# A change to a kernel

A Trainium2 kernel in Tile. Each change is traced through the code before it is run; then its result is given, and at the end why.

## The inputs

From the reference program:

~~~python
D_MODEL = 1024
BATCH = 1
SEQ = 512
DEPTH = 2
D_FF = 2816
FFN_RESIDUAL_SCALE = 0.5
EPS = 1e-6
BLOCK_Q = 128
A_WIDTH = 512
A_CONV = 3
B_WIDTH = 512
B_CONV = 31
C_HEADS = 4
C_QK_DIM = 64
C_V_DIM = 2 * C_QK_DIM
C_QK_WIDTH = C_HEADS * 2 * C_QK_DIM
C_V_WIDTH = C_HEADS * C_V_DIM
D_HEADS = 8
D_HEAD_DIM = 64
D_WIDTH = D_HEADS * D_HEAD_DIM
N_BRANCHES = 4
IN_SPLITS = (A_WIDTH, A_WIDTH, A_WIDTH,
             2 * B_WIDTH,
             C_QK_WIDTH, C_QK_WIDTH, C_V_WIDTH,
             D_WIDTH, D_WIDTH, D_WIDTH, D_HEADS,
             N_BRANCHES * D_MODEL)
IN_WIDTH = sum(IN_SPLITS)
kernel_name = 'hybrid_parallel_mixer_block'
_drawn_inputs = setup_inputs
def setup_inputs(seed: int = 0) -> dict:
    key = jax.random.key(seed)
    ks = jax.random.split(key, 40)
    it = iter(range(40))
    def nk():
        return ks[next(it)]
    def w(shape, fan_in):
        return jax.random.normal(nk(), shape, jnp.float32) * (fan_in ** -0.5)
    def gain(shape):
        return 1.0 + 0.05 * jax.random.normal(nk(), shape, jnp.float32)
    def small(shape, scale=0.02, offset=0.0):
        return offset + scale * jax.random.normal(nk(), shape, jnp.float32)
    L = DEPTH
    return {
        'x': jax.random.normal(nk(), (BATCH, SEQ, D_MODEL), jnp.float32),
        'ffn1_pre_g': gain((L, D_MODEL)),
        'ffn1_post_g': gain((L, D_MODEL)),
        'ffn1_w_gate': w((L, D_MODEL, D_FF), D_MODEL),
        'ffn1_w_up': w((L, D_MODEL, D_FF), D_MODEL),
        'ffn1_w_down': w((L, D_FF, D_MODEL), D_FF),
        'mix_pre_g': gain((L, D_MODEL)),
        'mix_post_g': gain((L, D_MODEL)),
        'w_in': w((L, D_MODEL, IN_WIDTH), D_MODEL),
        'a_conv_w': w((L, A_CONV, A_WIDTH), A_CONV),
        'a_w_out': w((L, A_WIDTH, D_MODEL), A_WIDTH),
        'b_conv_w': w((L, B_CONV, B_WIDTH), B_CONV),
        'b_conv_b': small((L, B_WIDTH)),
        'b_ln_g': gain((L, B_WIDTH)),
        'b_ln_b': small((L, B_WIDTH)),
        'b_w_out': w((L, B_WIDTH, D_MODEL), B_WIDTH),
        'c_lam_q1': small((L, C_QK_DIM), 0.1),
        'c_lam_k1': small((L, C_QK_DIM), 0.1),
        'c_lam_q2': small((L, C_QK_DIM), 0.1),
        'c_lam_k2': small((L, C_QK_DIM), 0.1),
        'c_subln_g': gain((L, C_V_DIM)),
        'c_w_out': w((L, C_V_WIDTH, D_MODEL), C_V_WIDTH),
        'd_forget_b': small((L, D_HEADS), 0.5, 3.0),
        'd_w_out': w((L, D_WIDTH, D_MODEL), D_WIDTH),
        'w_o': w((L, D_MODEL, D_MODEL), D_MODEL),
        'ffn2_pre_g': gain((L, D_MODEL)),
        'ffn2_post_g': gain((L, D_MODEL)),
        'ffn2_w_gate': w((L, D_MODEL, D_FF), D_MODEL),
        'ffn2_w_up': w((L, D_MODEL, D_FF), D_MODEL),
        'ffn2_w_down': w((L, D_FF, D_MODEL), D_FF),
    }
def setup_inputs(seed=0):
    import zlib
    import numpy as np
    out = dict(_drawn_inputs(seed))
    spreads = {}
    factors = {'b_conv_b': 3.007, 'b_ln_b': 5.868, 'c_lam_k2': 24.035}
    for name, (base, spread) in spreads.items():
        noise = np.random.default_rng([zlib.crc32(name.encode()), seed]).standard_normal(out[name].shape)
        drawn = base * np.exp(spread * noise) if base else spread * noise
        out[name] = __import__('jax').numpy.asarray(drawn.astype(out[name].dtype))
    for name, factor in factors.items():
        out[name] = (out[name] * factor).astype(out[name].dtype)
    return out
~~~

## The kernel

This version passes the check below.

~~~python
import math
from contextlib import ExitStack
import numpy as np
import concourse.bass as bass
import concourse.tile as tile
from concourse import mybir
F32 = mybir.dt.float32
F32R = mybir.dt.float32r
BF16 = mybir.dt.bfloat16
AF = mybir.ActivationFunctionType
ALU = mybir.AluOpType
P = 128
T = 512
D = 1024
DEPTH = 2
F = 2816
KD = D // P
KF = F // P
NQ = T // P
A_CONV, B_CONV = 3, 31
EPS = 1e-6
BIG = 1.0e30
OFF_AB, OFF_AC, OFF_AX, OFF_BA, OFF_BG = 0, 512, 1024, 1536, 2048
OFF_CQ, OFF_CK, OFF_CV = 2560, 3072, 3584
OFF_DQ, OFF_DK, OFF_DV, OFF_DF, OFF_G = 4096, 4608, 5120, 5632, 5640
CB = 8
NBLK = DEPTH * (2 * 3 * KD * KF + 800)
H = T // 2
HALVES = (slice(0, H), slice(H, T))
AHEAD = 3
CUT = {1: (3, 10), 3: (3, 10)}
_VECS = ("ffn1_pre_g", "ffn1_post_g", "mix_pre_g", "mix_post_g", "ffn2_pre_g", "ffn2_post_g",
         "a_conv_w", "b_conv_w", "b_conv_b", "b_ln_g", "b_ln_b", "c_subln_g")
_VCOLS = {"a_conv_w": 12, "b_conv_w": 124, "b_conv_b": 4, "b_ln_g": 4, "b_ln_b": 4, "c_subln_g": 1}
_VOFF = {}
_n = 0
for _v in _VECS:
    _VOFF[_v] = _n
    _n += _VCOLS.get(_v, 8)
VL = _n
NCOLS = DEPTH * VL
def build(tc, ws, xT, vecs, wdf, lamv, fb, consts, outT):
    nc = tc.nc
    order = []
    with ExitStack() as ctx:
        cp = ctx.enter_context(tc.tile_pool(name="cp", bufs=1))
        sp = ctx.enter_context(tc.tile_pool(name="sp", bufs=69))
        rawp = ctx.enter_context(tc.tile_pool(name="rawp", bufs=3))
        wp = ctx.enter_context(tc.tile_pool(name="wp", bufs=4))
        mp = ctx.enter_context(tc.tile_pool(name="mp", bufs=4))
        pp = ctx.enter_context(tc.tile_pool(name="pp", bufs=8, space=bass.MemoryType.PSUM))
        dp = ctx.enter_context(tc.tile_pool(name="dp", bufs=1, space=bass.MemoryType.DRAM))
        V, S, G, PE = nc.vector, nc.scalar, nc.gpsimd, nc.tensor
        cnt = [0]
        def nm(s):
            cnt[0] += 1
            return f"{s}{cnt[0]}"
        def slot(dt=F32, s="s"):
            return sp.tile([P, T], dt, tag="s", name=nm(s))
        def ps(s="p"):
            return pp.tile([P, T], F32, tag="p", name=nm(s))
        def small(n, s="m"):
            return mp.tile([P, n], F32, tag=f"m{n}", name=nm(s))
        cur = [None, None]
        ready = {}
        def load(c):
            raw = rawp.tile([P, CB * P], F32, tag="raw", name=nm("raw"))
            nc.sync.dma_start(out=raw, in_=ws[c])
            wh = wp.tile([P, CB * P], F32R, tag="wh", name=nm("wh"))
            wl = wp.tile([P, CB * P], F32R, tag="wl", name=nm("wl"))
            S.copy(out=wh, in_=raw)
            V.tensor_sub(out=wl, in0=raw, in1=wh.bitcast(F32))
            ready[c] = wh, wl
        def block(desc):
            i = len(order)
            order.append(desc)
            if i % CB == 0:
                c = i // CB
                for n in range(c, min(c + AHEAD + 1, NBLK // CB)):
                    if n not in ready:
                        load(n)
                cur[:] = ready[c]
            j = (i % CB) * P
            return cur[0][:, j:j + P], cur[1][:, j:j + P]
        late, spare = [], []
        def settle():
            while late:
                late.pop(0)()
        def cover(n=3):
            settle()
            for _ in range(min(n, len(spare))):
                spare.pop(0)()
        def mm3(out, w, x, first, last):
            PE.matmul(out=out, lhsT=w[0], rhs=x[0], start=first, stop=False)
            PE.matmul(out=out, lhsT=w[0], rhs=x[1], start=False, stop=False)
            PE.matmul(out=out, lhsT=w[1], rhs=x[0], start=False, stop=last)
        def group(descs, xs):
            out = ps()
            n = len(descs)
            for k, d in enumerate(descs):
                mm3(out, block(d), xs[k], k == 0, k == n - 1)
            cover()
            return out
        def lo_of(lo, src, hi, scale=None):
            if scale is None:
                V.tensor_sub(out=lo, in0=src, in1=hi.bitcast(F32))
            else:
                V.scalar_tensor_tensor(out=lo, in0=src, scalar=scale, in1=hi.bitcast(F32),
                                       op0=ALU.mult, op1=ALU.subtract)
        def hi_of(hi, src, scale=None):
            if scale is None:
                S.copy(out=hi, in_=src)
            else:
                S.activation(out=hi, in_=src, func=AF.Copy, scale=scale)
        def split(src, scale=None, s="x"):
            hi, lo = slot(F32R, s + "h"), slot(F32R, s + "l")
            hi_of(hi, src, scale)
            late.append(lambda: lo_of(lo, src, hi, scale))
            return hi, lo
        def colsum(col, acc, c):
            for i in range((c.stop - c.start) // P):
                PE.matmul(out=col[:, i:i + 1], lhsT=acc[:, c.start + i * P:c.start + (i + 1) * P], rhs=ones[:, 0:1],
                          start=True, stop=True)
        def rstd(col, width, factor=1.0):
            n = col.shape[1]
            var, r = small(n, "var"), small(n, "r")
            f2 = factor * factor
            V.tensor_scalar(out=var, in0=col, scalar1=1.0 / (width * f2), scalar2=EPS / f2, op0=ALU.mult, op1=ALU.add)
            G.tensor_tensor(out=r, in0=var, in1=mhalf[:, 0:n], op=ALU.pow)
            return r
        def diagonals(r):
            dg = slot(F32, "dg")
            for i in range(r.shape[1]):
                V.tensor_scalar(out=dg[:, i * P:(i + 1) * P], in0=ident, scalar1=r[:, i:i + 1], scalar2=None,
                                op0=ALU.mult)
            return dg
        def spread(out, dg, n):
            for i in range(n):
                PE.matmul(out=out[:, i * P:(i + 1) * P], lhsT=ones, rhs=dg[:, i * P:(i + 1) * P],
                          start=True, stop=True)
        def rows_of(acc, width):
            col = ps("col")
            colsum(col[:, 0:4], acc, slice(0, T))
            r = rstd(col[:, 0:4], width)
            box = [r]
            late.append(lambda: box.append(diagonals(r)))
            return box
        def square_into(acc, src):
            sq = slot(F32, "sq")
            S.activation(out=sq, in_=src, func=AF.Square)
            if acc is None:
                return sq
            V.tensor_add(out=acc, in0=acc, in1=sq)
            return acc
        def boundary(post, pre, first):
            xs = []
            def new_x(k, c):
                if len(xs) <= k:
                    xs.append((slot(F32R, "xh"), slot(F32R, "xl")))
                g = vcol(pre[0], pre[1], k)
                hi_of(xs[k][0][:, c], hT[k][:, c], g)
                return lambda: lo_of(xs[k][1][:, c], hT[k][:, c], xs[k][0][:, c], g)
            pf, blk = [], []
            def outer(k, c):
                if not pf:
                    pf.extend(ps("pf") for _ in range(4))
                if len(blk) <= k:
                    blk.append([block(first[f][k]) for f in range(4)])
                x = (xs[k][0][:, c], xs[k][1][:, c])
                for f in range(4):
                    mm3(pf[f][:, c], blk[k][f], x, k == 0, k == KD - 1)
            if post is None:
                c = slice(0, T)
                for k in range(KD):
                    new_x(k, c)()
                for k in range(KD):
                    outer(k, c)
            else:
                gname, l, factor, groups, ys, nt = post
                fg, acc = [slot(F32, "fg") for _ in range(KD)], None
                n = len(groups[-1])
                for m in range(KD - nt):
                    p = group(groups[m], ys)
                    acc = square_into(acc, p)
                    S.activation(out=fg[m], in_=p, func=AF.Copy, scale=vcol(gname, l, m))
                settle()
                hold, pl = [], {}
                def last(a, b, h):
                    c = HALVES[h]
                    for i in range(a, b):
                        m, k = KD - nt + i // n, i % n
                        if len(hold) <= i:
                            hold.append(block(groups[m][k]))
                        if k == 0:
                            if nt == 1 or h == 0:
                                pl[m, h] = ps("pl")
                            else:
                                pl[m, h] = pl[m, 0]
                        mm3(pl[m, h][:, c], hold[i], (ys[k][0][:, c], ys[k][1][:, c]), k == 0, k == n - 1)
                        if k == n - 1:
                            sq = slot(F32, "sq")
                            S.activation(out=sq[:, c], in_=pl[m, h][:, c], func=AF.Square)
                            V.tensor_add(out=acc[:, c], in0=acc[:, c], in1=sq[:, c])
                            S.activation(out=fg[m][:, c], in_=pl[m, h][:, c], func=AF.Copy, scale=vcol(gname, l, m))
                pend = []
                def update(rp, k, h):
                    c = HALVES[h]
                    V.tensor_mul(out=fg[k][:, c], in0=rp[:, :H], in1=fg[k][:, c])
                    V.tensor_add(out=hT[k][:, c], in0=hT[k][:, c], in1=fg[k][:, c])
                    if pre is None:
                        (nc.sync, nc.scalar)[k % 2].dma_start(out=outT[k * P:(k + 1) * P, c], in_=hT[k][:, c])
                        return
                    lo = new_x(k, c)
                    if pend:
                        pend.pop()()
                    pend.append(lo)
                last(0, nt * n, 0)
                cut1, cut2 = CUT[nt]
                last(0, cut1, 1)
                st = ps("st")
                colsum(st[:, H:H + 2], acc, HALVES[0])
                dg = diagonals(rstd(st[:, H:H + 2], D, factor))
                last(cut1, cut2, 1)
                spread(st, dg, 2)
                for k in range(4):
                    update(st, k, 0)
                last(cut2, nt * n, 1)
                for k in range(4, 6):
                    update(st, k, 0)
                if pre is not None:
                    outer(0, HALVES[0])
                st2 = ps("st")
                colsum(st2[:, H:H + 2], acc, HALVES[1])
                dg = diagonals(rstd(st2[:, H:H + 2], D, factor))
                for k in range(6, KD):
                    update(st, k, 0)
                if pre is not None:
                    for k in range(1, 4):
                        outer(k, HALVES[0])
                spread(st2, dg, 2)
                for k in range(KD):
                    update(st2, k, 1)
                    if k == 0 and pre is not None:
                        for j in range(4, KD):
                            outer(j, HALVES[0])
                if pre is None:
                    return None
                pend.pop()()
                for k in range(KD):
                    outer(k, HALVES[1])
            acc = None
            for k in range(KD):
                acc = square_into(acc, hT[k])
            pf.append(group(first[4], xs))
            box = rows_of(acc, D)
            pf.append(group(first[5], xs))
            st = ps("st")
            spread(st, box[1], NQ)
            rc = box[0]
            rb = slot(F32, "rb")
            S.copy(out=rb, in_=st)
            return xs, rc, rb, pf
        def ffn_first(l, n):
            return [[(f"ffn{n}_w_{w}", l, k, f * P) for k in range(KD)] for f in range(3) for w in ("gate", "up")]
        def ffn(l, n, entry):
            xs, rc, rb, pf = entry
            gs = []
            def gate(pg):
                x = slot()
                V.tensor_mul(out=x, in0=pg, in1=rb)
                S.activation(out=x, in_=x, func=AF.Silu)
                return x
            def up(pu, x):
                u = slot()
                V.tensor_mul(out=u, in0=pu, in1=rb)
                V.tensor_mul(out=u, in0=u, in1=x)
                gs.append(split(u, s="g"))
            for f in range(3):
                x = gate(pf[2 * f])
                up(pf[2 * f + 1], x)
            for f in range(3, KF):
                x = gate(group([(f"ffn{n}_w_gate", l, k, f * P) for k in range(KD)], xs))
                up(group([(f"ffn{n}_w_up", l, k, f * P) for k in range(KD)], xs), x)
            settle()
            groups = [[(f"ffn{n}_w_down", l, k, m * P) for k in range(KF)] for m in range(KD)]
            return f"ffn{n}_post_g", l, 0.5, groups, gs, 1
        def cols(l, c0):
            return [("w_in", l, k, c0) for k in range(KD)]
        def mix_first(l):
            return [cols(l, o + P * j) for j in range(3) for o in (OFF_BA, OFF_BG)]
        def mixer(l, entry):
            lam_init = 0.8 - 0.6 * math.exp(-0.3 * l)
            xs, rc, rb, pf = entry
            def proj(c0):
                return group(cols(l, c0), xs)
            def conv(y, acc, wname, width, j):
                def tap(i):
                    s = width - 1 - i
                    V.scalar_tensor_tensor(out=acc[:, s:], in0=y[:, :T - s], scalar=vcol(wname, l, i * 4 + j),
                                           in1=acc[:, s:], op0=ALU.mult, op1=ALU.add)
                return [lambda i=i: tap(i) for i in range(width - 2, -1, -1)]
            lm = small(4, "lm")
            lam_in = slot()
            nc.scalar.dma_start(out=lam_in[:, :256], in_=lamv[:, l * 256:(l + 1) * 256])
            for i in range(2):
                o = 128 * i
                V.tensor_tensor_reduce(out=lam_in[:, 256 + o:320 + o], in0=lam_in[:, o:o + 64],
                                       in1=lam_in[:, o + 64:o + 128], op0=ALU.mult, op1=ALU.add,
                                       scale=1.0, scalar=0.0, accum_out=lm[:, i:i + 1])
            S.activation(out=lm[:, 0:2], in_=lm[:, 0:2], func=AF.Exp)
            nlam = keep(1, "nlam")
            V.tensor_sub(out=nlam, in0=lm[:, 1:2], in1=lm[:, 0:1])
            V.tensor_scalar(out=nlam, in0=nlam, scalar1=-lam_init, scalar2=None, op0=ALU.add)
            subg = keep(1, "subg")
            V.tensor_scalar(out=subg, in0=vcol("c_subln_g", l, 0), scalar1=1.0 - lam_init, scalar2=None, op0=ALU.mult)
            yc = []
            def b_in(j, pa, pg):
                a, g = slot(F32, "ba"), slot()
                V.tensor_mul(out=g, in0=pg, in1=rb)
                S.activation(out=g, in_=g, func=AF.Tanh, scale=0.5)
                V.scalar_tensor_tensor(out=a, in0=pa, scalar=0.5, in1=rb, op0=ALU.mult, op1=ALU.mult)
                acc = slot(F32, "yc")
                def rest():
                    V.scalar_tensor_tensor(out=a, in0=g, scalar=1.0, in1=a, op0=ALU.add, op1=ALU.mult)
                    V.tensor_scalar(out=acc, in0=a, scalar1=vcol("b_conv_w", l, (B_CONV - 1) * 4 + j),
                                    scalar2=vcol("b_conv_b", l, j), op0=ALU.mult, op1=ALU.add)
                    spare.extend(conv(a, acc, "b_conv_w", B_CONV, j))
                late.append(rest)
                yc.append(acc)
            for j in range(3):
                b_in(j, pf[2 * j], pf[2 * j + 1])
            b_in(3, proj(OFF_BA + 3 * P), proj(OFF_BG + 3 * P))
            ya = []
            for j in range(4):
                c, x = slot(), slot()
                V.tensor_mul(out=c, in0=proj(OFF_AC + P * j), in1=rb)
                V.tensor_mul(out=x, in0=proj(OFF_AX + P * j), in1=rb)
                V.tensor_mul(out=c, in0=c, in1=x)
                acc = slot(F32, "za")
                V.tensor_scalar(out=acc, in0=c, scalar1=vcol("a_conv_w", l, (A_CONV - 1) * 4 + j), scalar2=None,
                                op0=ALU.mult)
                for tap in conv(c, acc, "a_conv_w", A_CONV, j):
                    tap()
                b = slot()
                V.tensor_mul(out=b, in0=proj(OFF_AB + P * j), in1=rb)
                V.tensor_mul(out=b, in0=b, in1=acc)
                ya.append(split(b, s="ya"))
            def values(c0, halfway=None):
                pv = [ps("pv") for _ in range(NQ)]
                for k in range(KD):
                    for j in range(4):
                        block(("w_in", l, k, c0 + P * j))
                    b0 = (len(order) - 4) % CB * P
                    wh, wl = cur[0][:, b0:b0 + T], cur[1][:, b0:b0 + T]
                    for t in range(NQ):
                        xh, xl = xs[k][0][:, t * P:(t + 1) * P], xs[k][1][:, t * P:(t + 1) * P]
                        PE.matmul(out=pv[t], lhsT=xh, rhs=wh, start=k == 0, stop=False)
                        PE.matmul(out=pv[t], lhsT=xh, rhs=wl, start=False, stop=False)
                        PE.matmul(out=pv[t], lhsT=xl, rhs=wh, start=False, stop=k == KD - 1)
                    if k % 2 == 1:
                        cover()
                return [split(pv[t], scale=rc[:, t:t + 1], s="v") for t in range(NQ)]
            def q_of(c0):
                q = slot()
                V.scalar_tensor_tensor(out=q, in0=proj(c0), scalar=-0.125, in1=rb, op0=ALU.mult, op1=ALU.mult)
                return split(q, s="q")
            def k_of(c0):
                k = slot()
                V.tensor_mul(out=k, in0=proj(c0), in1=rb)
                return split(k, s="k")
            def scores(q, k, m, i, masked):
                p = ps("sc")
                n = max(2, i + 1) * P
                r = slice(64 * m, 64 * m + 64)
                c = slice(i * P, (i + 1) * P)
                PE.matmul(out=p[:, :n], lhsT=q[0][r, c], rhs=k[0][r, :n], start=True, stop=False)
                PE.matmul(out=p[:, :n], lhsT=q[0][r, c], rhs=k[1][r, :n], start=False, stop=False)
                PE.matmul(out=p[:, :n], lhsT=q[1][r, c], rhs=k[0][r, :n], start=False, stop=not masked)
                if masked:
                    PE.matmul(out=p[:, c], lhsT=identb, rhs=maskb, start=False, stop=True)
                return p
            def triangle(dt, s):
                a, b, c = slot(dt, s), slot(dt, s), slot(dt, s)
                return [c[:, :P], b[:, :2 * P], c[:, P:], a]
            def exponentials(p, e, bias, sums):
                mx = small(1, "mx")
                n = e.shape[1]
                V.tensor_tensor_reduce(out=e, in0=p[:, :n], in1=bias, op0=ALU.add, op1=ALU.min, scale=1.0,
                                       scalar=3.0e38, accum_out=mx)
                S.activation(out=e, in_=e, func=AF.Exp, scale=-1.0, bias=mx, accum_out=sums)
            def transposed(rows):
                hi, lo = triangle(F32R, "ph"), triangle(F32R, "pl")
                out = []
                for j in range(NQ):
                    p = ps("pt")
                    for i in range(j, NQ):
                        PE.transpose(out=p[:, (i - j) * P:(i - j + 1) * P], in_=rows[i][:, j * P:(j + 1) * P],
                                     identity=ident)
                    n = NQ - 1 - j
                    hi_of(hi[n], p[:, :(n + 1) * P])
                    lo_of(lo[n], p[:, :(n + 1) * P], hi[n])
                    out.append((hi[n], lo[n]))
                return out
            def weigh(pt, v, c):
                p = ps("o")
                for j in range(NQ):
                    vh, vl = v[j][0][:, c:c + P], v[j][1][:, c:c + P]
                    o = p[:, j * P:]
                    PE.matmul(out=o, lhsT=vh, rhs=pt[j][0], start=j == 0, stop=False)
                    PE.matmul(out=o, lhsT=vh, rhs=pt[j][1], start=False, stop=False)
                    PE.matmul(out=o, lhsT=vl, rhs=pt[j][0], start=False, stop=j == NQ - 1)
                return p
            merged = [None] * KD
            gates = {}
            def gate(br, m):
                p = proj(OFF_G + br * D + m * P)
                g = slot()
                V.tensor_mul(out=g, in0=p, in1=rb)
                S.activation(out=g, in_=g, func=AF.Tanh, scale=0.5)
                gates[br, m] = g
            def merge(br, m, ys):
                wname = ("a_w_out", "b_w_out", "c_w_out", "d_w_out")[br]
                g = gates.pop((br, m))
                py = group([(wname, l, k, m * P) for k in range(4)], ys)
                V.scalar_tensor_tensor(out=g, in0=g, scalar=1.0, in1=py, op0=ALU.add, op1=ALU.mult)
                if br == 0:
                    merged[m] = g
                else:
                    V.tensor_add(out=merged[m], in0=merged[m], in1=g)
            vc = values(OFF_CV)
            q, k = q_of(OFF_CQ), k_of(OFF_CK)
            gate(0, 0)
            oc = []
            for hd in range(4):
                settle()
                bias = slot(F32, "bias")
                S.mul(out=bias, in_=dist, mul=2.0 ** (-2 * (hd + 1)))
                es = [triangle(F32, "e0"), triangle(F32, "e1")]
                sums = [small(2, "sums") for _ in range(NQ)]
                def combine(i):
                    V.reciprocal(out=sums[i], in_=sums[i])
                    V.tensor_mul(out=sums[i][:, 1:2], in0=sums[i][:, 1:2], in1=nlam)
                    V.tensor_scalar(out=es[1][i], in0=es[1][i], scalar1=sums[i][:, 1:2], scalar2=None, op0=ALU.mult)
                    V.scalar_tensor_tensor(out=es[0][i], in0=es[0][i], scalar=sums[i][:, 0:1], in1=es[1][i],
                                           op0=ALU.mult, op1=ALU.add)
                for i in range(NQ):
                    for m in range(2):
                        exponentials(scores(q, k, m, i, False), es[m][i], bias[:, (NQ - 1 - i) * P:],
                                     sums[i][:, m:m + 1])
                    if i:
                        combine(i - 1)
                late.append(lambda: combine(NQ - 1))
                if hd < 3:
                    q, k = q_of(OFF_CQ + P * (hd + 1)), k_of(OFF_CK + P * (hd + 1))
                else:
                    q, k = q_of(OFF_DQ), k_of(OFF_DK)
                pt = transposed(es[0])
                merge(0, 2 * hd, ya)
                gate(0, 2 * hd + 1)
                p = weigh(pt, vc, P * hd)
                o = slot(F32, "o")
                S.copy(out=o, in_=p)
                acc = square_into(None, p)
                merge(0, 2 * hd + 1, ya)
                box = rows_of(acc, P)
                gate(0, 2 * hd + 2) if hd < 3 else gate(2, 0)
                st = ps("st")
                spread(st, box[1], NQ)
                V.tensor_mul(out=o, in0=st, in1=o)
                oc.append(split(o, scale=subg, s="oc"))
            pd = ps("df")
            w8 = mp.tile([P, KD * 8], F32, tag="w8", bufs=1, name=nm("w8"))
            nc.scalar.dma_start(out=w8, in_=wdf[l])
            w8h = mp.tile([P, KD * 8], F32R, tag="w8h", bufs=1, name=nm("w8h"))
            w8l = mp.tile([P, KD * 8], F32R, tag="w8l", bufs=1, name=nm("w8l"))
            hi_of(w8h, w8)
            lo_of(w8l, w8, w8h)
            for j in range(KD):
                mm3(pd[0:8, :], (w8h[:, 8 * j:8 * j + 8], w8l[:, 8 * j:8 * j + 8]), xs[j], j == 0, j == KD - 1)
            z, e, one8 = slot(), slot(), slot()
            V.memset(one8[0:8], 1.0)
            V.tensor_mul(out=z[0:8], in0=pd[0:8], in1=rb[0:8])
            V.tensor_scalar(out=z[0:8], in0=z[0:8], scalar1=fbt[:, l:l + 1], scalar2=None, op0=ALU.add)
            S.activation(out=e[0:8], in_=z[0:8], func=AF.Abs)
            S.activation(out=e[0:8], in_=e[0:8], func=AF.Exp, scale=-1.0)
            S.activation(out=e[0:8], in_=e[0:8], func=AF.Ln, bias=1.0)
            V.tensor_scalar(out=z[0:8], in0=z[0:8], scalar1=0.0, scalar2=None, op0=ALU.min)
            V.tensor_sub(out=z[0:8], in0=z[0:8], in1=e[0:8])
            V.tensor_tensor_scan(out=e[0:8], data0=one8[0:8], data1=z[0:8], initial=0.0, op0=ALU.mult, op1=ALU.add)
            cum = dp.tile([8, T], F32, name=nm("cum"))
            nc.scalar.dma_start(out=cum, in_=e[0:8])
            vd = values(OFF_DV)
            gate(2, 1)
            def b_norm():
                while spare:
                    spare.pop(0)()
                tot = slot()
                V.tensor_add(out=tot, in0=yc[0], in1=yc[1])
                V.tensor_add(out=tot, in0=tot, in1=yc[2])
                V.tensor_add(out=tot, in0=tot, in1=yc[3])
                yield
                mu = ps("mu")
                PE.matmul(out=mu, lhsT=onesm, rhs=tot, start=True, stop=True)
                acc = None
                for j in range(4):
                    V.tensor_sub(out=yc[j], in0=yc[j], in1=mu)
                    acc = square_into(acc, yc[j])
                yield
                box = rows_of(acc, 512)
                yield
                st = ps("st")
                spread(st, box[1], NQ)
                ts = []
                for j in range(4):
                    V.tensor_mul(out=yc[j], in0=st, in1=yc[j])
                    V.tensor_scalar(out=yc[j], in0=yc[j], scalar1=vcol("b_ln_g", l, j), scalar2=vcol("b_ln_b", l, j),
                                    op0=ALU.mult, op1=ALU.add)
                    ts.append(slot())
                    S.activation(out=ts[j], in_=yc[j], func=AF.Tanh, scale=0.5)
                yield
                for j in range(4):
                    V.scalar_tensor_tensor(out=yc[j], in0=ts[j], scalar=1.0, in1=yc[j], op0=ALU.add, op1=ALU.mult)
                yield
            od, steps = [], b_norm()
            for pr in range(4):
                settle()
                o = slot(F32, "od")
                nxt = [None, None]
                for m in range(2):
                    bias = slot(F32, "cb")
                    nc.scalar.dma_start(out=bias, in_=cum[2 * pr + m:2 * pr + m + 1, :].broadcast_to([P, T]))
                    e = triangle(F32, "e")
                    sums = [small(1, "sums") for _ in range(NQ)]
                    def scale_rows(i):
                        V.reciprocal(out=sums[i], in_=sums[i])
                        V.tensor_scalar(out=e[i], in0=e[i], scalar1=sums[i], scalar2=None, op0=ALU.mult)
                    for i in range(NQ):
                        exponentials(scores(q, k, m, i, True), e[i], bias[:, :(i + 1) * P], sums[i])
                        if i:
                            scale_rows(i - 1)
                    late.append(lambda: scale_rows(NQ - 1))
                    if pr < 3:
                        nxt[m] = (q_of, k_of)[m]((OFF_DQ, OFF_DK)[m] + P * (pr + 1))
                    else:
                        gate(1, m)
                    pt = transposed(e)
                    u = 2 * pr + m
                    if u > 1:
                        next(steps, None)
                    if u + 2 < KD:
                        gate(2, u + 2)
                    else:
                        gate(1, u - 4)
                    p = weigh(pt, vd, P * pr)
                    S.copy(out=o[64 * m:64 * m + 64], in_=p[64 * m:64 * m + 64])
                    merge(2, u, oc)
                if pr < 3:
                    q, k = nxt
                od.append(o)
            yb = [split(y, scale=0.5, s="yb") for y in yc]
            for m in range(KD):
                if (1, m) not in gates:
                    gate(1, m)
                settle()
                merge(1, m, yb)
            yd = [split(o, s="yd") for o in od]
            for m in range(KD):
                gate(3, m)
                settle()
                merge(3, m, yd)
                merged[m] = split(merged[m], scale=0.5, s="mg")
            settle()
            return "mix_post_g", l, 1.0, [[("w_o", l, k, m * P) for k in range(KD)] for m in range(KD)], merged, 3
        vec = cp.tile([P, NCOLS], F32, name="vec")
        nc.scalar.dma_start(out=vec, in_=vecs)
        hT = [cp.tile([P, T], F32, name=f"h{k}") for k in range(KD)]
        for k in range(KD):
            (nc.sync, nc.scalar)[k % 2].dma_start(out=hT[k], in_=xT[k * P:(k + 1) * P, :])
        cst = cp.tile([P, 2 * P + T], F32, name="cst")
        nc.scalar.dma_start(out=cst, in_=consts)
        ident, maskf, dist = cst[:, 0:P], cst[:, P:2 * P], cst[:, 2 * P:]
        fbt = cp.tile([8, DEPTH], F32, name="fbt")
        nc.scalar.dma_start(out=fbt, in_=fb)
        identb = cp.tile([P, P], BF16, name="identb")
        V.tensor_copy(out=identb, in_=ident)
        maskb = cp.tile([P, P], BF16, name="maskb")
        V.tensor_copy(out=maskb, in_=maskf)
        ones = cp.tile([P, P], F32, name="ones")
        V.memset(ones, 1.0)
        onesm = cp.tile([P, P], F32, name="onesm")
        V.memset(onesm, 1.0 / 512)
        mhalf = cp.tile([P, 4], F32, name="mhalf")
        V.memset(mhalf, -0.5)
        def keep(n, s):
            return cp.tile([P, n], F32, name=nm(s))
        def vcol(name, l, j):
            c = l * VL + _VOFF[name] + j
            return vec[:, c:c + 1]
        post = None
        for l in range(DEPTH):
            post = ffn(l, 1, boundary(post, ("ffn1_pre_g", l), ffn_first(l, 1)))
            post = mixer(l, boundary(post, ("mix_pre_g", l), mix_first(l)))
            post = ffn(l, 2, boundary(post, ("ffn2_pre_g", l), ffn_first(l, 2)))
        boundary(post, None, None)
    return order
def _pack(inputs):
    cols = []
    for l in range(DEPTH):
        for n in _VECS:
            cols.append(np.asarray(inputs[n])[l].reshape(-1, P))
    vecs = np.ascontiguousarray(np.concatenate(cols, 0).T)
    wdf = np.ascontiguousarray(
        np.asarray(inputs["w_in"])[:, :, OFF_DF:OFF_DF + 8].reshape(DEPTH, KD, P, 8).transpose(0, 2, 1, 3)
        .reshape(DEPTH, P, KD * 8))
    lam = np.stack([np.asarray(inputs[n]) for n in ("c_lam_q1", "c_lam_k1", "c_lam_q2", "c_lam_k2")], 1).reshape(-1)
    lamv = np.ascontiguousarray(np.broadcast_to(lam, (P, lam.size)))
    fb = np.ascontiguousarray(np.asarray(inputs["d_forget_b"]).T)
    q, c = np.arange(P)[:, None], np.arange(T)[None, :] - (T - P)
    dist = np.where(c <= q, q - c, BIG * 256).astype(np.float32)
    mask = np.where(np.arange(P)[None, :] > q, BIG, 0.0).astype(np.float32)
    consts = np.concatenate([np.eye(P, dtype=np.float32), mask, dist], 1)
    xT = np.ascontiguousarray(np.asarray(inputs["x"])[0].T)
    return {"xT": xT, "vecs": vecs, "wdf": wdf, "lamv": lamv, "fb": fb, "consts": consts}
def _stream(inputs, order):
    W = {n: np.asarray(inputs[n]) for n in {d[0] for d in order}}
    ws = np.empty((NBLK // CB, P, CB * P), np.float32)
    for i, (n, l, k, c) in enumerate(order):
        ws[i // CB, :, (i % CB) * P:(i % CB + 1) * P] = W[n][l, k * P:(k + 1) * P, c:c + P]
    return ws
def kernel(**inputs):
    import concourse.bacc as bacc
    from concourse.bass_utils import run_bass_kernel_spmd
    arrays = _pack(inputs)
    nc = bacc.Bacc("TRN2", target_bir_lowering=False, num_devices=1)
    shapes = {n: a.shape for n, a in arrays.items()} | {"ws": (NBLK // CB, P, CB * P)}
    aps = {n: nc.dram_tensor(n, list(s), F32, kind="ExternalInput").ap() for n, s in shapes.items()}
    outT = nc.dram_tensor("outT", [D, T], F32, kind="ExternalOutput").ap()
    with tile.TileContext(nc) as tc:
        order = build(tc, outT=outT, **aps)
    assert len(order) == NBLK
    arrays["ws"] = _stream(inputs, order)
    r = run_bass_kernel_spmd(nc, [arrays], core_ids=[0])
    return np.ascontiguousarray(r.results[0]["outT"].T)[None]
~~~

## The check

Each version is built for the chip and then run in the instruction-level simulator with its race detector on. The run must end, and the outputs must be finite and agree with the reference within bounds. A version can fail by a data race, a semaphore race, a deadlock, NaN or inf, wrong values, a read of memory that it has not written, or a refusal by the build. The simulator fills memory that was never written with NaN and refuses most reads of bytes that still belong to an earlier tile. Tile gives a tile its slot at its first write; tiles of one tag take their slots in the order in which the code first writes them, while other ready work may be reordered; a deadlock over slots is found when the kernel is built. The race detector takes semaphore waits and drains, with what follows from them, as order. Queue order serves between TensorE's matmuls and transposes, except in the row-tile case below; on another engine it does not order a compute instruction's write after an earlier compute instruction's read, whatever the distance. It also counts as data races, when nothing orders them, two engines on one PSUM bank and 32-partition quadrant, reads included; two matmuls from different row tiles of one tiling mode into one bank and quadrant; and two Pool instructions in which different Q7 cores both read or both write the same 16 partitions, the cores being counted from each operand's start partition. A wait on an engine's compute instruction covers its earlier compute instructions. Most reads of SBUF or PSUM bytes last written under another tensor's name are refused, padding included.

## Change 1, to the kernel above

~~~diff
--- before.py
+++ after.py
@@ -27,6 +27,7 @@
 NBLK = DEPTH * (2 * 3 * KD * KF + 800)
 H = T // 2
 HALVES = (slice(0, H), slice(H, T))
+LANES = (slice(0, 64), slice(64, P))
 AHEAD = 3
 CUT = {1: (3, 10), 3: (3, 10)}
 _VECS = ("ffn1_pre_g", "ffn1_post_g", "mix_pre_g", "mix_post_g", "ffn2_pre_g", "ffn2_post_g",
@@ -345,7 +346,7 @@
                 V.tensor_mul(out=b, in0=proj(OFF_AB + P * j), in1=rb)
                 V.tensor_mul(out=b, in0=b, in1=acc)
                 ya.append(split(b, s="ya"))
-            def values(c0, halfway=None):
+            def values(c0):
                 pv = [ps("pv") for _ in range(NQ)]
                 for k in range(KD):
                     for j in range(4):
@@ -359,28 +360,51 @@
                         PE.matmul(out=pv[t], lhsT=xl, rhs=wh, start=False, stop=k == KD - 1)
                     if k % 2 == 1:
                         cover()
-                return [split(pv[t], scale=rc[:, t:t + 1], s="v") for t in range(NQ)]
+                return pv
+            def paired(p, scale):
+                out = []
+                for g in range(2):
+                    src = p[:, g * H:(g + 1) * H].rearrange("p (a m d) -> p a m d", a=2, m=2)
+                    v = slot(F32R, "v2")
+                    w = v.rearrange("p (a f d) -> p a f d", a=2, f=4)
+                    hi, lo = w[:, :, 0::3, :], w[:, :, 1:3, :]
+                    hi_of(hi, src, scale)
+                    late.append(lambda lo=lo, src=src, hi=hi: lo_of(lo, src, hi, scale))
+                    out.append(v)
+                return out
             def q_of(c0):
                 q = slot()
                 V.scalar_tensor_tensor(out=q, in0=proj(c0), scalar=-0.125, in1=rb, op0=ALU.mult, op1=ALU.mult)
-                return split(q, s="q")
+                hi, lo = [slot(F32R, "qh"), slot(F32R, "qh")], slot(F32R, "ql")
+                for m in range(2):
+                    hi_of(hi[m][LANES[m]], q[LANES[m]])
+                for m in range(2):
+                    hi_of(hi[m][LANES[1 - m]], q[LANES[m]])
+                late.extend(lambda m=m: lo_of(lo[LANES[m]], q[LANES[m]], hi[m][LANES[m]]) for m in range(2))
+                return hi, lo
             def k_of(c0):
                 k = slot()
                 V.tensor_mul(out=k, in0=proj(c0), in1=rb)
-                return split(k, s="k")
+                hl = [slot(F32R, "k"), slot(F32R, "k")]
+                for m in range(2):
+                    hi_of(hl[m][LANES[m]], k[LANES[m]])
+                late.extend(lambda m=m: lo_of(hl[m][LANES[1 - m]], k[LANES[m]], hl[m][LANES[m]]) for m in range(2))
+                return hl
             def scores(q, k, m, i, masked):
                 p = ps("sc")
                 n = max(2, i + 1) * P
-                r = slice(64 * m, 64 * m + 64)
+                r = LANES[m]
                 c = slice(i * P, (i + 1) * P)
-                PE.matmul(out=p[:, :n], lhsT=q[0][r, c], rhs=k[0][r, :n], start=True, stop=False)
-                PE.matmul(out=p[:, :n], lhsT=q[0][r, c], rhs=k[1][r, :n], start=False, stop=False)
-                PE.matmul(out=p[:, :n], lhsT=q[1][r, c], rhs=k[0][r, :n], start=False, stop=not masked)
+                PE.matmul(out=p[:, :n], lhsT=q[0][m][:, c], rhs=k[m][:, :n], start=True, stop=False)
+                PE.matmul(out=p[:, :n], lhsT=q[1][r, c], rhs=k[m][r, :n], start=False, stop=not masked)
                 if masked:
                     PE.matmul(out=p[:, c], lhsT=identb, rhs=maskb, start=False, stop=True)
                 return p
-            def triangle(dt, s):
+            def triangle(dt, s, padded=False):
                 a, b, c = slot(dt, s), slot(dt, s), slot(dt, s)
+                if padded:
+                    G.tensor_copy(out=b[:, 2 * P:3 * P], in_=zeros[:, :P])
+                    return [b[:, 2 * P:], b[:, :2 * P], c[:, :3 * P], a]
                 return [c[:, :P], b[:, :2 * P], c[:, P:], a]
             def exponentials(p, e, bias, sums):
                 mx = small(1, "mx")
@@ -389,26 +413,27 @@
                                        scalar=3.0e38, accum_out=mx)
                 S.activation(out=e, in_=e, func=AF.Exp, scale=-1.0, bias=mx, accum_out=sums)
             def transposed(rows):
-                hi, lo = triangle(F32R, "ph"), triangle(F32R, "pl")
+                hi, lo = triangle(F32R, "ph", True), triangle(F32R, "pl", True)
                 out = []
                 for j in range(NQ):
                     p = ps("pt")
                     for i in range(j, NQ):
                         PE.transpose(out=p[:, (i - j) * P:(i - j + 1) * P], in_=rows[i][:, j * P:(j + 1) * P],
                                      identity=ident)
-                    n = NQ - 1 - j
-                    hi_of(hi[n], p[:, :(n + 1) * P])
-                    lo_of(lo[n], p[:, :(n + 1) * P], hi[n])
-                    out.append((hi[n], lo[n]))
+                    n = (NQ - j) * P
+                    h, o = hi[NQ - 1 - j], lo[NQ - 1 - j]
+                    w = h.shape[1]
+                    hi_of(h[:, w - n:], p[:, :n])
+                    lo_of(o[:, w - n:], p[:, :n], h[:, w - n:])
+                    out.append((h, o))
                 return out
-            def weigh(pt, v, c):
+            def weigh(pt, v):
                 p = ps("o")
                 for j in range(NQ):
-                    vh, vl = v[j][0][:, c:c + P], v[j][1][:, c:c + P]
-                    o = p[:, j * P:]
-                    PE.matmul(out=o, lhsT=vh, rhs=pt[j][0], start=j == 0, stop=False)
-                    PE.matmul(out=o, lhsT=vh, rhs=pt[j][1], start=False, stop=False)
-                    PE.matmul(out=o, lhsT=vl, rhs=pt[j][0], start=False, stop=j == NQ - 1)
+                    o = p[:, T - pt[j][0].shape[1]:]
+                    for i, (x, h) in enumerate(v[j]):
+                        PE.matmul(out=o, lhsT=x, rhs=pt[j][h], start=j == 0 and i == 0,
+                                  stop=j == NQ - 1 and i == len(v[j]) - 1)
                 return p
             merged = [None] * KD
             gates = {}
@@ -427,7 +452,7 @@
                     merged[m] = g
                 else:
                     V.tensor_add(out=merged[m], in0=merged[m], in1=g)
-            vc = values(OFF_CV)
+            vc = [split(p, scale=rc[:, t:t + 1], s="v") for t, p in enumerate(values(OFF_CV))]
             q, k = q_of(OFF_CQ), k_of(OFF_CK)
             gate(0, 0)
             oc = []
@@ -457,7 +482,8 @@
                 pt = transposed(es[0])
                 merge(0, 2 * hd, ya)
                 gate(0, 2 * hd + 1)
-                p = weigh(pt, vc, P * hd)
+                c = slice(P * hd, P * (hd + 1))
+                p = weigh(pt, [((v[0][:, c], 0), (v[0][:, c], 1), (v[1][:, c], 0)) for v in vc])
                 o = slot(F32, "o")
                 S.copy(out=o, in_=p)
                 acc = square_into(None, p)
@@ -471,15 +497,22 @@
             pd = ps("df")
             w8 = mp.tile([P, KD * 8], F32, tag="w8", bufs=1, name=nm("w8"))
             nc.scalar.dma_start(out=w8, in_=wdf[l])
-            w8h = mp.tile([P, KD * 8], F32R, tag="w8h", bufs=1, name=nm("w8h"))
-            w8l = mp.tile([P, KD * 8], F32R, tag="w8l", bufs=1, name=nm("w8l"))
-            hi_of(w8h, w8)
-            lo_of(w8l, w8, w8h)
+            w8s = slot(F32R, "w8s")
+            w8v, src = w8s.rearrange("p (k c) -> p k c", c=64), w8.rearrange("p (k c) -> p k c", c=8)
+            blank = zeros[:, :24 * KD].rearrange("p (k c) -> p k c", c=24)
+            G.tensor_copy(out=w8v[:, :, 8:32], in_=blank)
+            G.tensor_copy(out=w8v[:, :, 40:64], in_=blank)
+            hi_of(w8v[:, :, 0:8], src)
+            lo_of(w8v[:, :, 32:40], src, w8v[:, :, 0:8])
             for j in range(KD):
-                mm3(pd[0:8, :], (w8h[:, 8 * j:8 * j + 8], w8l[:, 8 * j:8 * j + 8]), xs[j], j == 0, j == KD - 1)
+                for h in range(2):
+                    PE.matmul(out=pd[0:64, :], lhsT=w8s[:, 64 * j:64 * j + 64], rhs=xs[j][h], start=j == 0 and h == 0,
+                              stop=j == KD - 1 and h == 1)
             z, e, one8 = slot(), slot(), slot()
             V.memset(one8[0:8], 1.0)
-            V.tensor_mul(out=z[0:8], in0=pd[0:8], in1=rb[0:8])
+            S.copy(out=z[0:8], in_=pd[32:40])
+            V.tensor_add(out=z[0:8], in0=pd[0:8], in1=z[0:8])
+            V.tensor_mul(out=z[0:8], in0=z[0:8], in1=rb[0:8])
             V.tensor_scalar(out=z[0:8], in0=z[0:8], scalar1=fbt[:, l:l + 1], scalar2=None, op0=ALU.add)
             S.activation(out=e[0:8], in_=z[0:8], func=AF.Abs)
             S.activation(out=e[0:8], in_=e[0:8], func=AF.Exp, scale=-1.0)
@@ -489,7 +522,7 @@
             V.tensor_tensor_scan(out=e[0:8], data0=one8[0:8], data1=z[0:8], initial=0.0, op0=ALU.mult, op1=ALU.add)
             cum = dp.tile([8, T], F32, name=nm("cum"))
             nc.scalar.dma_start(out=cum, in_=e[0:8])
-            vd = values(OFF_DV)
+            vd = [paired(p, rc[:, t:t + 1]) for t, p in enumerate(values(OFF_DV))]
             gate(2, 1)
             def b_norm():
                 while spare:
@@ -551,8 +584,10 @@
                         gate(2, u + 2)
                     else:
                         gate(1, u - 4)
-                    p = weigh(pt, vd, P * pr)
-                    S.copy(out=o[64 * m:64 * m + 64], in_=p[64 * m:64 * m + 64])
+                    c = slice(P * (u % 4), P * (u % 4 + 1))
+                    p = weigh(pt, [((v[u // 4][:, c], 0), (v[u // 4][:, c], 1)) for v in vd])
+                    S.copy(out=o[LANES[m]], in_=p[LANES[1 - m]])
+                    late.append(lambda p=p, o=o, r=LANES[m]: V.tensor_add(out=o[r], in0=p[r], in1=o[r]))
                     merge(2, u, oc)
                 if pr < 3:
                     q, k = nxt
@@ -589,6 +624,8 @@
         V.memset(ones, 1.0)
         onesm = cp.tile([P, P], F32, name="onesm")
         V.memset(onesm, 1.0 / 512)
+        zeros = cp.tile([P, 24 * KD], F32, name="zeros")
+        V.memset(zeros, 0.0)
         mhalf = cp.tile([P, 4], F32, name="mhalf")
         V.memset(mhalf, -0.5)
         def keep(n, s):
~~~

### Trace

1. The hunks in order.
- `LANES`: partitions 0:64 and 64:128.
- `values` returns the four PSUM tiles `pv` (tag p) unsplit.
- `paired`: two F32R slots "v2" per `pv[t]`, with strided views `hi`, `lo`.
- `q_of`: three F32R slots, partition-shifted `hi_of`. `k_of`: two slots, `lo` written to the opposite lane.
- `scores`: one 128-row matmul, then one 64-row matmul at row 64m, same PSUM tile.
- `triangle`: padded form, a GpSimd copy of `zeros` into F32R `b[:, 256:384]`.
- `transposed`, `weigh`: right-aligned writes, a list of (lhsT, half) pairs.
- `vc` split outside `values`; the C call of `weigh`.
- Forget gate: slot `w8s`, two GpSimd copies, output `pd[0:64]`, `z` summed from `pd[32:40]` and `pd[0:8]`.
- `vd` through `paired`; the D call of `weigh`, a shifted copy and a late add.
- `zeros` [128, 192] F32 in `cp`.

2. Weight stream. No `block` call is added or removed, so `len(order) == NBLK` still holds.

3. `paired`, values. `src` is [p, a=2, m=2, d=64]; head u = 4g+2a+m. `w` is [p, 2, 4, 64]. `0::3` picks f=0,3 and `1:3` picks f=1,2. Per a: f0 = hi(m0), f1 = lo(m0), f2 = lo(m1), f3 = hi(m1). All 512 columns are written. `c = P*(u%4)` gives [hi|lo] for m=0 and [lo|hi] for m=1 (u=0: columns 0:128; u=3: 384:512, a=1, f2,f3; u=7: g=1, same columns). The hi product lands on `LANES[m]`, the lo product on `LANES[1-m]`. `S.copy(out=o[LANES[m]], in_=p[LANES[1 - m]])` then `o[r] = p[r] + o[r]` sums both. The lambda binds `p`, `o`, `r` by default; it runs in `cover` inside `merge(2, u, oc)`. The `lo_of` of `vd` runs in `gate(2, 1)`, before any `weigh`. Correct.

4. `q_of`, `k_of`. `hi[m]` holds q-hi of head m on both lanes; `hl[m]` holds k-hi on `LANES[m]`, k-lo on the other. The 128-row contraction gives qh·kh + qh·kl; the second matmul gives ql·kh on lane r. Are the late writes done in time? `q_of`'s are settled by the next `proj`; `k_of`'s by `gate(0, 0)`, by `merge`, or by `gate(2, u + 2)`. Every partition read has a writer. The shifted `lo_of` has inputs `k[LANES[m]]` and `hl[m][LANES[m]]` at one start partition, so the build's comparison of SBUF input partitions (NCC_IBIR297, in the Trainium skill, "VectorE: DVE Perf Modes") is met; only the output moves, to 0 or 64.

5. Row tiles in `scores`. Do the two matmuls collide in one bank? The first spans rows 0:128, the second rows 64m:64m+64. The check counts different row tiles of one tiling mode. These two have different modes and overlapping rows. The old code already followed a 64-row matmul at row 64 with the 128-row mask matmul into the same bank, and the rule's wording excludes that pair. Two 64-row matmuls at rows 0 and 64 go to separate `ps("sc")` tiles, each preceded by its own 128-row matmul. A reused bank passes through the `exponentials` read first, which is a semaphore wait. Not certain, but no fault follows from the stated rule.

6. Padded triangle. Returned views: [0] = `b[:, 256:512]`, [1] = `b[:, :256]`, [2] = `c[:, :384]`, [3] = `a`.
- j=0: n=512, h=`a`, full write.
- j=1: n=384, h=`c[:, :384]`, full write.
- j=2: n=256, h=`b[:, :256]`.
- j=3: n=128, w=256, write `b[:, 384:512]`; `b[:, 256:384]` holds the zeros.
`c[:, 384:]` is never written and never read. In `weigh` the outputs start at 0, 128, 256, 256. For j=3 the zero half adds nothing to query block 2 and the data half reaches columns 384:512. `start` is set only on j=0, i=0, covering all 512 columns; every later matmul accumulates on set bits. The C list keeps the three old products.

7. Slot order. `b` is now first written by GpSimd, then `a`, `c`. The copy needs a free "s" slot and only `zeros` as input. GpSimd also runs the `pow` in `rstd`; a copy held for a slot ahead of it matters only when the pool is full, which step 10 counts.

8. GpSimd operands. `zeros`, `b` and `w8v` are SBUF and start at partition 0, so core k handles partitions 16k:16k+16 in every copy; no two different cores share partitions. Two copies into `w8v[:, :, 8:32]` and `[40:64]` are disjoint. The F32 to F32R output on GpSimd is new: the Trainium skill does not say whether it is refused. A cast on write is what makes an F32R matmul operand here, and `zeros` is memset in `build` before `mixer` is traced. The remaining risk is a build refusal that the printed lines do not show.

9. Forget gate. Per k: columns 0:8 hi, 8:32 zero, 32:40 lo, 40:64 zero; 24·8 = 192 matches `zeros`. All 64 columns are written. `pd[0:64]` gets hi·x on 0:8 and lo·x on 32:40 over 16 matmuls, `start` on the first only. `S.copy` reads `pd[32:40]`, start partition 32; the `tensor_add` reads `pd[0:8]` with one PSUM input and waits on `z`. The extra lo·xl term only adds accuracy. `pd` is created before these matmuls and written by them alone.

10. Pool `sp`, 69 slots. Growth: q takes 3 instead of 2, so +1 for the current and +1 for the next; `vd` stays 8 (4×2); `w8s` +1 briefly. Live set in the D loop, pr=2, m=1: `xs` 16, `rb` 1, `merged` 8, `yc` 4, `oc` 8, `vd` 8, current q,k at most 5, next q 3, next k 2 plus its F32 `k` 1, `od` 3, `bias` 1, `e` 3, triangles 6, gates up to 3, `ts` 4. The raw sum is 76, above 69, so it needs resolving. At `transposed`, current q,k and `bias` are dead (−6), giving 70; `ts` is live only from u=5's step to u=6's: at u=5 `transposed` precedes `next(steps)`, so −4 gives 66; after it `e` and `k` are dead (−4) and `ts` enters: 66, plus one gate. Gates live at `transposed` are 2 (u, u+1), so 65 and 66. At u=6 (pr=3, m=0): current q,k for m=1 are `hi[1]`, `lo`, `hl[1]` = 3, `od` 3, `e` 3, triangles 6, `ts` 4, gates (2,6), (2,7), (1,0) = 3, base 45: 67. Within 69.

11. C loop peak. Base: `xs` 16, `rb` 1, `ya` 8, `vc` 8, `yc` 4, `ba` up to 4, `merged` up to 8, `oc` 6 = 55; at hd=3 next q,k 5 plus 1, `es` 6, triangles 6, gate 1 would be 74. `ba` drains: 120 taps at 3 per `cover` finish after 40 covers, reached by hd=2; `merged` is 6 at hd=3; `es[1]` dies after `combine`. So 49 + 6 + 3 + 6 + 1 = 65.

12. SBUF. `zeros` adds 768 bytes per partition; removing `w8h`, `w8l` frees 512. Net 256. Total: `sp` 141,312; `rawp` 12,288; `wp` 32,768; `cp` 16,384 + 3,072 + 1,576 + 512 + 1,024 + 768 plus small tiles, about 23,600; `mp` 640. Sum about 210,600 against about 212,800: fits by about 2 KiB.

13. PSUM. `pv` holds 4 banks until its late `lo_of`, as before. `p` in D lives one group longer. ScalarE and VectorE reads of one bank are serialised by Tile.

14. Weighing. No certain fault was found. The riskiest new access is the 128-row then 64-row pair in `scores`, closed by `rhs=k[m][:, :n]` spanning all rows in another mode. Next come the 67-of-69 slot peak and the GpSimd F32R writes. The forecast is a pass.

Verdict before the run: it passes the check (chance of passing: 66 in 100).

### Result

The version was refused by the build.

~~~text
AssertionError: scalar_tensor_tensor: in1 lowers to [[512, 128], [256, 2], [192, 2], [1, 64]], which has 3 free dimensions of more than one element; the compiler back end takes at most two besides the partition dimension (contiguous dimensions merge: slice or rearrange the operand so that they do, or issue one scalar_tensor_tensor per outer index) (the compiler back end: "ScalarTensorTensor instruction requires 2D or 3D inputs")
  line 91, in cover: settle()
  line 89, in settle: late.pop(0)()
  line 372, in <lambda>: late.append(lambda lo=lo, src=src, hi=hi: lo_of(lo, src, hi, scale))
  line 109, in lo_of: V.scalar_tensor_tensor(out=lo, in0=src, scalar=scale, in1=hi.bitcast(F32),
~~~

## Trying a fix

The message refuses in1 of a `scalar_tensor_tensor` called from the late `lo_of` in `paired`. There in1 is `hi.bitcast(F32)`, and `hi = w[:, :, 0::3, :]`. In `w` of shape [p, 2, 4, 64], index a steps 256, quarters 0 and 3 lie 192 apart, and d is 64 contiguous elements: [256, 2], [192, 2], [1, 64]. Nothing merges, so three free dimensions remain against two allowed. `src` merges to one run of 256, and `lo`, quarters 1 and 2, to two runs of 128. The change's `0::3` layout together with one subtraction over both a sets the fault off. A repair can present at most two free dimensions to `scalar_tensor_tensor` and keep the [hi|lo], [lo|hi] order that `weigh` slices. Subtracting per a does so. The other new `lo_of` calls have one or two free dimensions.

~~~diff
--- before.py
+++ after.py
@@ -370,5 +370,6 @@
                     hi, lo = w[:, :, 0::3, :], w[:, :, 1:3, :]
                     hi_of(hi, src, scale)
-                    late.append(lambda lo=lo, src=src, hi=hi: lo_of(lo, src, hi, scale))
+                    late.extend(lambda a=a, lo=lo, src=src, hi=hi: lo_of(lo[:, a], src[:, a], hi[:, a], scale)
+                                for a in range(2))
                     out.append(v)
                 return out
~~~

Each subtraction now reads `hi[:, a]` as [192, 2], [1, 64], while `src[:, a]` and `lo[:, a]` each merge to 128 elements. The two pieces write all of `lo`, and `gate(2, 1)` still settles both before `weigh`. No slot, bank or byte is added. What the refusal may have hidden is the later trace, chiefly the peak of 67 of 69 slots, the `scores` matmul pair and the later allocation. The counts close, so a pass is likelier than not. Chance of passing: 80 in 100.

The patched version passed the check.

The passing run confirms that 128-element pieces of `lo` and `src` with a two-dimensional `hi` build and compute right; the patched version was not run on a chip. The patch cures the fault: all of the change stays, and no order is added beyond the pieces' own. It gives up the single subtraction per half, so `paired` issues four per tile instead of two. The slot counts were not measured, only found deadlock-free. No other printed line needs mending.

## Why change 1 failed

The rule comes from the build's message: a `scalar_tensor_tensor` operand may keep at most two free dimensions of more than one element, after contiguous ones merge. `lo_of` takes that instruction only when it has a `scale`. Before the change this branch received only whole tiles or column slices, one free dimension each, so the limit was never exceeded.

On a chip. The build refuses this version, so no program exists and nothing reaches a chip.

The trace in hindsight. Step 3 went wrong. It listed "`0::3` picks f=0,3 and `1:3` picks f=1,2", checked which values land where, and ended "Correct." It assumed that a four-dimensional view is legal for every instruction that receives it. Following `hi` into the scaled branch of `lo_of` and writing out its steps would have shown the three free dimensions that the build refuses. Step 14 then ranked `scores`, the slot peak and the GpSimd writes; the patched version keeps all three and passes.

Other slips, none bearing on the result: at u=5 step 10 counts the F32 `k` as dead when `ts` enters, though its deferred `lo_of` runs only in `gate(2, u + 2)`, after `next(steps, None)`. It also omits the `dg` slot that `b_norm` holds from u=4 to its `spread` at u=5. In step 11, "reached by hd=2" is one cover short: 21 covers precede the C loop and each head adds 6, so hd=2 ends at 39, and the 40th falls in `q_of(OFF_DQ)` at hd=3, still before `transposed`.

To carry over. When a change passes a rearranged or strided view into `scalar_tensor_tensor`, also through a helper such as `lo_of`, write out the step and count of each operand and merge the contiguous dimensions; more than two free dimensions left means the build refuses it.
